# A change to a kernel

A Trainium2 kernel in raw Bass. Each change is traced through the code before it is run; then its result is given, and at the end why.

## The inputs

From the reference program:

~~~python
D_MODEL = 1024
BATCH = 1
SEQ = 1024
DEPTH = 1
DEC_BATCH = 8
DEC_SEQ = 16
PAST_LEN = 128
CHUNK = 64
Q_BLOCK = 128
HEAD_DIM = 64
SB_HEADS = 8
FOX_HEADS = 8
SB_WIDTH = SB_HEADS * HEAD_DIM
FOX_WIDTH = FOX_HEADS * HEAD_DIM
IN_WIDTH = 3 * SB_WIDTH + 3 * FOX_WIDTH + FOX_HEADS
N_GROUPS = 4
EXPERTS_PER_GROUP = 4
N_EXPERTS = N_GROUPS * EXPERTS_PER_GROUP
TOP_K = 2
EXPERT_HIDDEN = 256
N_MOD = 6
RMS_EPS = 1e-6
kernel_name = 'stickbreak_fox_hmoe_stream_step'
_drawn_inputs = setup_inputs
def setup_inputs(seed: int = 0) -> dict:
    key = jax.random.key(seed)
    ks = jax.random.split(key, 32)
    f32 = jnp.float32
    def nrm(k, shape, scale):
        return jax.random.normal(k, shape, f32) * scale
    d = D_MODEL
    return {
        'x_prompt': nrm(ks[0], (BATCH, SEQ, d), 1.0),
        'x_sample': nrm(ks[1], (DEC_BATCH, DEC_SEQ, d), 1.0),
        'cache_sb_k': nrm(ks[2], (DEPTH, DEC_BATCH, SB_HEADS, PAST_LEN, HEAD_DIM), 1.0),
        'cache_sb_v': nrm(ks[3], (DEPTH, DEC_BATCH, SB_HEADS, PAST_LEN, HEAD_DIM), 1.0),
        'cache_fox_k': nrm(ks[4], (DEPTH, DEC_BATCH, FOX_HEADS, PAST_LEN, HEAD_DIM), 1.0),
        'cache_fox_v': nrm(ks[5], (DEPTH, DEC_BATCH, FOX_HEADS, PAST_LEN, HEAD_DIM), 1.0),
        'cache_fox_logf': jax.nn.log_sigmoid(2.0 + nrm(ks[6], (DEPTH, DEC_BATCH, FOX_HEADS, PAST_LEN), 1.0)),
        'c_prompt': nrm(ks[7], (BATCH, d), 1.0),
        'c_sample': nrm(ks[8], (DEC_BATCH, d), 1.0),
        'w_ada': nrm(ks[9], (DEPTH, d, N_MOD * d), d ** -0.5),
        'b_ada': nrm(ks[10], (DEPTH, N_MOD * d), 0.01),
        'g_mix': 1.0 + nrm(ks[11], (DEPTH, d), 0.02),
        'w_in': nrm(ks[12], (DEPTH, d, IN_WIDTH), d ** -0.5),
        'b_f': 2.0 + nrm(ks[13], (DEPTH, FOX_HEADS), 0.1),
        'w_ba': nrm(ks[14], (DEPTH, SB_WIDTH, d), SB_WIDTH ** -0.5),
        'w_bb': nrm(ks[15], (DEPTH, FOX_WIDTH, d), FOX_WIDTH ** -0.5),
        'w_gate': nrm(ks[16], (DEPTH, d, 2 * d), d ** -0.5),
        'b_gate': nrm(ks[17], (DEPTH, 2 * d), 0.01),
        'w_out': nrm(ks[18], (DEPTH, d, d), d ** -0.5),
        'g_moe': 1.0 + nrm(ks[19], (DEPTH, d), 0.02),
        'w_rg': nrm(ks[20], (DEPTH, d, N_GROUPS), d ** -0.5),
        'b_rg': nrm(ks[21], (DEPTH, N_GROUPS), 0.01),
        'w_re': nrm(ks[22], (DEPTH, d, N_EXPERTS), d ** -0.5),
        'b_re': nrm(ks[23], (DEPTH, N_EXPERTS), 0.01),
        'w1': nrm(ks[24], (DEPTH, N_EXPERTS, d, EXPERT_HIDDEN), d ** -0.5),
        'w3': nrm(ks[25], (DEPTH, N_EXPERTS, d, EXPERT_HIDDEN), d ** -0.5),
        'w2': nrm(ks[26], (DEPTH, N_EXPERTS, EXPERT_HIDDEN, d), EXPERT_HIDDEN ** -0.5),
        'g_final': 1.0 + nrm(ks[27], (d,), 0.02),
    }
def setup_inputs(seed=0):
    import zlib
    import numpy as np
    out = dict(_drawn_inputs(seed))
    spreads = {}
    factors = {'b_gate': 22.662,
     'b_rg': 55.438,
     'b_re': 60.634,
     'g_final': 30.141,
     'g_mix': 2.779,
     'cache_fox_logf': 2.843,
     'g_moe': 3.749}
    for name, (base, spread) in spreads.items():
        noise = np.random.default_rng([zlib.crc32(name.encode()), seed]).standard_normal(out[name].shape)
        drawn = base * np.exp(spread * noise) if base else spread * noise
        out[name] = __import__('jax').numpy.asarray(drawn.astype(out[name].dtype))
    for name, factor in factors.items():
        out[name] = (out[name] * factor).astype(out[name].dtype)
    return out
~~~

## The kernel

This version passes the check below. Parts that the changes do not touch are left out, as marked.

~~~python
import concourse.bass as bass
from concourse import mybir
from contextlib import ExitStack
F32 = mybir.dt.float32
F32R = mybir.dt.float32r
BF16 = mybir.dt.bfloat16
I32 = mybir.dt.int32
ACT = mybir.ActivationFunctionType
ALU = mybir.AluOpType
AX = mybir.AxisListType.X
P = 128
D = 1024
KD = D // P
SEQ = 1024
NB, NQ, PAST = 8, 16, 128
T = SEQ + NB * NQ
TT = T // P
CH = 384
NC = T // CH
HD, H = 64, 8
PAIRS = H // 2
PASTS = NB * PAST
SB_Q, SB_K, SB_V = 0, 512, 1024
FX_Q, FX_K, FX_V, FX_F = 1536, 2048, 2560, 3072
NG, EG, NE, EH = 4, 4, 16, 256
SLOT_TILES = 33
SLOTS = SLOT_TILES * P
MASKED = -1.0e30
EPS = 1e-6
class Count:
    def __init__(self, sem, base=0):
        self.sem, self.base, self.n = sem, base, 0
    def inc(self, ins):
        ins.then_inc(self.sem, 1)
        self.n += 1
        return self.value()
    def value(self):
        return self.base + self.n
    def then_wait(self, eng, ins):
        eng.wait_ge(self.sem, self.inc(ins))
def program(nc, x_prompt, x_sample, cache_sb_k, cache_sb_v, cache_fox_k, cache_fox_v, cache_fox_logf,
            c_prompt, c_sample, w_ada, b_ada, g_mix, w_in, b_f, w_ba, w_bb, w_gate, b_gate, w_out,
# ... lines 43 to 45 left out
    ada_d = scratch("ada_d", (6, NB + 1, D))
    qkhi_d = scratch("qkhi_d", (2 * KD, P, T))
    qklo_d = scratch("qklo_d", (2 * KD, P, T))
    kchi_d = scratch("kchi_d", (KD, P, PASTS))
    kclo_d = scratch("kclo_d", (KD, P, PASTS))
    v_d = scratch("v_d", (T, D))
    F_d = scratch("F_d", (H, SEQ + PASTS + P))
    gate_d = scratch("gate_d", (2 * KD, P, T))
    x1_d = scratch("x1_d", (T, D))
    h2_d = scratch("h2_d", (T, D))
    moe_d = scratch("moe_d", (SLOTS, D))
    top = ExitStack()
    def holder(ctx, stage):
        taken = []
        def give_back():
            nc.clear_and_free_semaphores(taken)
            nc.all_engine_barrier()
        def sem(name):
            taken.append(nc.alloc_semaphore(f"{stage}_{name}"))
            return taken[-1]
        if stage != "all":
            ctx.callback(give_back)
        sb = lambda name, shape, dt=F32: ctx.enter_context(nc.sbuf_tensor(f"{stage}_{name}", shape, dt))
        return sb, sem
    with top:
        sb, sem = holder(top, "all")
        ident = sb("ident", [P, P])
        identb = sb("identb", [P, P], BF16)
        ones = sb("ones", [P, P])
        eps = sb("eps", [P, 1])
        vecT = sb("vecT", [P, 2 * KD])
        G = top.enter_context(nc.psum_tensor("G", [P, 6, 512], F32))
        TB = top.enter_context(nc.psum_tensor("TB", [P, 2, 512], F32))
        def stage_pre(hhi, hlo, chi, clo):
            ctx = ExitStack()
# ... lines 81 to 114 stand in the diff
                        r, half = GROUPS[c // 4]
                        if c >= 4:
                            sp.wait_ge(w_lo, c - 3)
                        col = r * D + half * 512
                        sp.dma_start(raw[c % 4][:], w_ada_v[:, 2 * (c % 4):2 * (c % 4) + 2, col:col + 512]).then_inc(w_in_[c % 4], 16)
                    def load_x(t):
                        src = x_prompt[0, t * P:(t + 1) * P, :] if t < TT - 1 else x_sample.rearrange("b i n -> (b i) n")
# ... lines 122 to 135 stand in the diff
                    step.inc(pool.memset(ident[:], 0.0))
                    step.inc(pool.memset(ones[:], 1.0))
                    step.then_wait(pool, pool.memset(eps[:], EPS))
# ... lines 139 to 243 stand in the diff
                            dve.wait_ge(chunk_done, c - 2)
# ... lines 245 to 285 stand in the diff
                sb, sem = holder(ctx, "proj")
                wraw = [sb(f"wraw{j}", [P, KD, P]) for j in range(3)]
                whi = [sb(f"whi{j}", [P, KD, P], F32R) for j in range(2)]
                wlo = [sb(f"wlo{j}", [P, KD, P], F32R) for j in range(2)]
                wvhi = sb("wvhi", [P, KD, 512], F32R)
                wvlo = sb("wvlo", [P, KD, 512], F32R)
                ohi = [sb(f"ohi{j}", [P, T], F32R) for j in range(2)]
                olo = [sb(f"olo{j}", [P, T], F32R) for j in range(2)]
                full = [sb(f"full{j}", [P, T]) for j in range(2)]
                tok = [sb(f"tok{j}", [P, 3 * 512]) for j in range(2)]
                cache = [sb(f"cache{j}", [P, NB, P]) for j in range(2)]
                chi = sb("chi", [P, PASTS], F32R)
                clo = sb("clo", [P, PASTS], F32R)
                bf = sb("bf", [H, 1])
                F = sb("F", [H, SEQ + PASTS + P])
                zero = sb("zero", [H, 1])
                z, e, cl = full[0][0:H, :], full[1][0:H, :], cache[0][0:H].rearrange("h b n -> h (b n)")
                NR = NB + 1
                w_in_ = [sem(f"w_in{j}") for j in range(3)]
                cache_in = [sem(f"cache_in{j}") for j in range(2)]
                bf_in, cl_in, padded = sem("bf_in"), sem("cl_in"), sem("padded")
                w_hi, w_lo, prod_done, ev_act, ev_dve, k_full = (sem("w_hi"), sem("w_lo"), sem("prod_done"), sem("ev_act"), sem("ev_dve"), sem("k_full"))
                k_turned, k_taken, c_turned, c_hi, c_lo = sem("k_turned"), sem("k_taken"), sem("c_turned"), sem("c_hi"), sem("c_lo")
                f_act, f_dve, e_ready, logf_ready, F_ready = sem("f_act"), sem("f_dve"), sem("e_ready"), sem("logf_ready"), sem("F_ready")
                o_out = [sem(f"o_out{j}") for j in range(2)]
                t_out = [sem(f"t_out{j}") for j in range(2)]
                g_out = [sem(f"g_out{j}") for j in range(2)]
                c_out, lf_out = sem("c_out"), sem("lf_out")
                a_in, a_out = [sem(f"a_in{j}") for j in range(2)], [sem(f"a_out{j}") for j in range(2)]
                a_step = sem("a_step")
                block = ctx.enter_context(nc.Block())
                w_v = w_in[0].rearrange("(k p) n -> p k n", p=P)
                wg_v = w_gate[0].rearrange("(k p) n -> p k n", p=P)
                qk = lambda p: [("q", 0, p), ("k", 0, p), ("q", 1, p), ("k", 1, p)]
                units = ([("f",)] + [("v", 0, c) for c in range(3)] + qk(0) + [("v", 1, c) for c in range(3)] +
# ... lines 321 to 326 left out
                def wide_chunk(src, col, c, last_use):
                    return (src[:, 2 * c:2 * c + 2, col:col + 512], wvhi[:, 2 * c:2 * c + 2, :].rearrange("p k n -> p (k n)"),
                            wvlo[:, 2 * c:2 * c + 2, :].rearrange("p k n -> p (k n)"), last_use)
                def add(step, chunk):
                    splits[step].append(len(chunks))
                    chunks.append(chunk)
                def add_col(step, u):
                    kind = units[u]
                    if kind[0] == "f":
                        src, m = w_v[:, :, FX_F:FX_F + H], 0
                    elif kind[0] == "g":
                        src, m = wg_v[:, :, kind[1] * P:(kind[1] + 1) * P], len(ring)
                    else:
                        col = {("q", 0): SB_Q, ("k", 0): SB_K, ("q", 1): FX_Q, ("k", 1): FX_K}[kind[0:2]] + kind[2] * P
                        src, m = w_v[:, :, col:col + P], len(ring)
# ... lines 342 to 344 left out
                    add(step, (src, whi[m % 2][:, :, 0:n], wlo[m % 2][:, :, 0:n], last_use))
                    need[u] = len(chunks)
                add_col(0, 0)
                for c in range(4):
                    add(0, wide_chunk(w_v, SB_V, c, None))
                for u in (1, 2, 3):
                    need[u] = len(chunks)
                for u in range(1, NU):
                    if units[u][0] not in "va":
                        add_col(u, u)
                    if FIRST_COL + 1 <= u < FIRST_COL + 5:
                        add(u, wide_chunk(w_v, FX_V, u - FIRST_COL - 1, FIRST_COL - 1))
# ... lines 357 to 359 left out
                    for ahead in (1, 0):
                        if u + ahead < NU and units[u + ahead][0] == "a":
                            _, r, half = units[u + ahead]
                            last_use = u + ahead - 3 if (r, half) != (2, 0) else FIRST_COL + 6
                            for c in (0, 1) if ahead else (2, 3):
                                add(u, wide_chunk(wa_v, r * D + half * 512, c, last_use))
# ... lines 366 to 376 left out
                V_STORES, K_STORES = lambda c: 16 * (1 + (3 if c < 2 else 2 + NB)), 16 * (2 + NB)
                t_bytes = [V_STORES(x[2]) if x[0] == "v" else K_STORES for x in units if x[0] in "vk"]
                t_before = [[sum(b for i, b in enumerate(t_bytes[:n]) if i % 2 == j) for n in range(len(t_bytes) + 1)] for j in range(2)]
                def banks(u):
                    return G[:, 3 * (u % 2):3 * (u % 2) + 3, :]
                def turned_k(m, part):
                    return (TB[:, 0, :], TB[:, 1, :], TB[:, 0, 0:P])[part]
                @block.gpsimd
                def _(pool):
                    pool.memset(whi[0][:].bitcast(F32), 0.0).then_inc(padded, 1)
                    pool.memset(wlo[0][:].bitcast(F32), 0.0).then_inc(padded, 1)
                    pool.memset(zero[:], 0.0).then_inc(padded, 1)
                @block.sync
                def _(sp):
                    def load(c):
                        if c >= 3:
                            sp.wait_ge(w_lo, c - 2)
                        src, hi, _, _ = chunks[c]
# ... lines 395 to 397 left out
                        sp.dma_start(dst, src).then_inc(w_in_[c % 3], 16)
                    def load_cache(c):
# ... lines 400 to 402 left out
                        src = (cache_fox_k if f else cache_sb_k)[0].rearrange("b h k d -> k h b d")
                        for h in range(2):
                            sp.dma_start(cache[c % 2][:, :, h * HD:(h + 1) * HD], src[:, 2 * p + h]).then_inc(cache_in[c % 2], 16)
                    def store(u):
                        kind = units[u]
                        if kind[0] == "f":
                            sp.wait_ge(logf_ready, 1)
                            sp.dma_start(lf_p[0, 0], z[:, 0:SEQ]).then_inc(lf_out, 16)
                            sp.dma_start(lf_s[0].rearrange("b h i -> h b i"), z[:, SEQ:T].rearrange("h (b i) -> h b i", i=NQ)).then_inc(lf_out, 16)
                            sp.wait_ge(F_ready, 1)
                            sp.dma_start(F_d, F[:]).then_inc(lf_out, 16)
                        elif kind[0] == "v":
# ... lines 415 to 420 left out
                            for i in range(3):
# ... lines 422 to 425 left out
                                else:
                                    for b in range(NB):
                                        sp.dma_start(o_s[0, b].rearrange("h q d -> q h d"),
                                                     tv[b * NQ:(b + 1) * NQ, i, :].rearrange("q (h d) -> q h d", d=HD)).then_inc(t_out[j], 16)
                        elif kind[0] in "qk":
# ... lines 431 to 435 left out
                        elif kind[0] == "a":
                            _, r, half = kind
                            sp.wait_ge(ev_dve, dve_n[u])
                            sp.dma_start(ada_d[r, :, half * 512:(half + 1) * 512], tok[a_n[u] % 2][0:NR, 0:512]).then_inc(a_out[a_n[u] % 2], 16)
# ... lines 440 to 443 left out
                    def store_k(u):
# ... lines 445 to 448 left out
                        kt = tok[j][:, 0:T].rearrange("p (t n) -> p t n", n=P)
# ... lines 450 to 452 left out
                        for b in range(NB):
                            sp.dma_start(o_s[0, b, 2 * p:2 * p + 2].rearrange("h q d -> q h d"),
                                         kt[b * NQ:(b + 1) * NQ, TT - 1, :].rearrange("q (h d) -> q h d", d=HD)).then_inc(t_out[j], 16)
                    def load_bias(u):
                        _, r, half = units[u]
# ... lines 458 to 463 left out
                        col = r * D + half * 512
                        sp.dma_start(stage[0:NR, 512:1024], b_ada[:, col:col + 512].to_broadcast([NR, 512])).then_inc(a_in[a_n[u] % 2], 16)
                        sp.dma_start(stage[0:NR, 1024:1536], g_moe[:, half * 512:(half + 1) * 512].to_broadcast([NR, 512])).then_inc(a_in[a_n[u] % 2], 16)
                    def store_cache(c):
                        sp.wait_ge(c_hi, c + 1)
                        sp.dma_start(kchi_d[c], chi[:].bitcast(F32)).then_inc(c_out, 16)
                        sp.wait_ge(c_lo, c + 1)
                        sp.dma_start(kclo_d[c], clo[:].bitcast(F32)).then_inc(c_out, 16)
# ... lines 472 to 502 left out
                def _(pe):
                    pe.wait_ge(padded, 3)
                    def turn_k(u, part):
# ... lines 506 to 512 left out
                        src = full[m % 2]
                        for b in range(4 * part, min(4 * part + 4, TT)):
                            x = pe.transpose(turned_k(m, part)[:, (b % 4) * P:(b % 4 + 1) * P], src[:, b * P:(b + 1) * P], ident[:])
                        x.then_inc(k_turned, 1)
                    def turn_cache(c):
# ... lines 518 to 520 left out
                        else:
                            pe.wait_ge(c_lo, c)
                        for b in range(NB):
                            x = pe.transpose(TB[:, b // 4, (b % 4) * P:(b % 4 + 1) * P], cache[c % 2][:, b, :], ident[:])
                        x.then_inc(c_turned, 1)
                    for u in range(NU):
                        kind = units[u]
                        g = 3 * (u % 2)
                        pe.wait_ge(w_lo, need[u])
# ... lines 530 to 533 left out
                        for k in range(KD):
                            if kind[0] == "v":
                                for i in range(3):
                                    t = 3 * kind[2] + i
                                    for q, (a, w) in enumerate(((hhi, wvhi), (hhi, wvlo), (hlo, wvhi))):
                                        m = pe.matmul(G[:, g + i, :], a[:, k, t * P:(t + 1) * P], w[:, k, :],
                                                      start=k == 0 and q == 0, stop=k == KD - 1 and q == 2)
                            elif kind[0] == "a":
                                for q, (a, w) in enumerate(((cshi, wvhi), (cshi, wvlo), (cslo, wvhi))):
                                    m = pe.matmul(G[:, g, :], a[:, k, :], w[:, k, :], start=k == 0 and q == 0, stop=k == KD - 1 and q == 2)
# ... lines 544 to 559 left out
                def _(act):
                    def high(c):
# ... lines 562 to 565 left out
                        src = wraw[c % 3][:, :, 0:H] if c == 0 else wraw[c % 3][:]
                        if len(hi.shape) == 2:
                            src = src.rearrange("p k n -> p (k n)")
                        act.activation(hi, src, ACT.Copy).then_inc(w_hi, 1)
                    act.wait_ge(padded, 3)
                    for u in range(NU):
# ... lines 572 to 578 left out
                        if c is not None:
# ... lines 580 to 582 left out
                            act.activation(chi[:].rearrange("p (c n) -> p c n", n=512), TB[:, 0:2, :], ACT.Copy).then_inc(c_hi, 1)
                        if kind[0] != "a":
                            act.wait_ge(prod_done, u + 1)
                        src = banks(u)[:, :, 0:CH]
                        three = lambda b: b[:].rearrange("p (c n) -> p c n", n=CH)
                        if kind[0] == "f":
# ... lines 589 to 593 left out
                            step.then_wait(act, act.activation(e, z, ACT.Abs))
                            step.then_wait(act, act.activation(e, e, ACT.Exp, scale=-1.0))
                            act.activation(e, e, ACT.Ln, bias=1.0).then_inc(e_ready, 1)
                        elif kind[0] == "v":
# ... lines 598 to 600 left out
                            act.activation(tok[n % 2][:].rearrange("p (c n) -> p c n", n=512), banks(u), ACT.Copy).then_inc(ev_act, 1)
                        elif kind[0] in "qk":
                            n = o_n[u] - 1
                            if kind[0] == "k":
# ... lines 605 to 609 left out
                                act.activation(three(full[m % 2]), src, ACT.Copy).then_inc(k_full, 1)
                            if n >= 2:
                                act.wait_ge(o_out[n % 2], 32 * (n // 2))
                            act.activation(three(ohi[n % 2]), src, ACT.Copy, scale=scale_of(kind)).then_inc(ev_act, 1)
                        elif kind[0] == "g":
# ... lines 615 to 620 left out
                            act.activation(three(full[j]), src, ACT.Sigmoid, bias=vecT[:, kind[1]:kind[1] + 1]).then_inc(ev_act, 1)
                @block.vector
                def _(dve):
                    def low(c):
                        _, hi, lo, last_use = chunks[c]
                        dve.wait_ge(w_hi, c + 1)
                        if last_use is not None:
                            dve.wait_ge(prod_done, last_use + 1)
                        src = wraw[c % 3][:, :, 0:H] if c == 0 else wraw[c % 3][:]
                        if len(hi.shape) == 2:
                            src = src.rearrange("p k n -> p (k n)")
                        dve.tensor_tensor(lo, src, hi.bitcast(F32), ALU.subtract).then_inc(w_lo, 1)
                    def forget():
                        step = Count(f_dve)
                        dve.wait_ge(e_ready, 1)
                        dve.scalar_tensor_tensor(z, z, 0.0, e, ALU.min, ALU.subtract).then_inc(logf_ready, 1)
# ... lines 637 to 640 left out
                        for b in range(NB):
                            lo, new = SEQ + b * PAST, SEQ + PASTS + b * NQ
                            step.then_wait(dve, dve.tensor_tensor_scan(F[:, lo:lo + PAST], cl[:, b * PAST:(b + 1) * PAST],
# ... lines 644 to 649 left out
                    for u in range(NU):
# ... lines 651 to 665 left out
                        if c is not None:
                            dve.wait_ge(c_hi, c + 1)
                            if c:
                                dve.wait_ge(c_out, 32 * c)
                            dve.tensor_tensor(clo[:].rearrange("p (c n) -> p c n", n=512), TB[:, 0:2, :],
                                              chi[:].bitcast(F32).rearrange("p (c n) -> p c n", n=512), ALU.subtract).then_inc(c_lo, 1)
                        if kind[0] == "f":
                            forget()
                        elif kind[0] in "qk":
# ... lines 675 to 679 left out
                            dve.scalar_tensor_tensor(three(olo[n % 2]), banks(u)[:, :, 0:CH], scale_of(kind), three(ohi[n % 2].bitcast(F32)),
                                                     ALU.mult, ALU.subtract).then_inc(ev_dve, 1)
                        elif kind[0] == "a":
                            _, r, half = kind
# ... lines 684 to 688 left out
                            ins = dve.tensor_tensor(st[:, 0:512], G[0:NR, 3 * (u % 2), :], st[:, 512:1024], ALU.add)
                            if r == 4:
                                ins.then_inc(a_step, 1)
                                dve.wait_ge(a_step, half + 1)
                                ins = dve.scalar_tensor_tensor(st[:, 0:512], st[:, 0:512], 1.0, st[:, 1024:1536], ALU.add, ALU.mult)
                            ins.then_inc(ev_dve, 1)
        def stage_items(yhi, ylo):
            ctx = ExitStack()
            with ctx:
                sb, sem = holder(ctx, "items")
                both = range(2)
# ... lines 700 to 718 left out
                qk_in = [sem(f"qk_in{f}") for f in both]
                v_in = [sem(f"v_in{f}") for f in both]
# ... lines 721 to 723 left out
                turned, t_taken, pv_done, y_hi, y_lo = sem("turned"), sem("t_taken"), sem("pv_done"), sem("y_hi"), sem("y_lo")
# ... lines 725 to 740 left out
                def _(pool):
# ... lines 742 to 748 left out
                    step.then_wait(pool, pool.memset(SC[:, SEQ:SEQ + 1], 1.0))
                    for f in both:
                        fill = -MASKED if f else MASKED
                        for m in (mdiag[f], mnew[f]):
                            step.then_wait(pool, pool.affine_select(out=m[:], in_=m[:], compare_op=ALU.is_ge, fill=fill, base=0 if f else -1,
                                                                    pattern=[[-1, P]], channel_multiplier=1))
                        v = mnew[f][:].rearrange("p (b i) -> p b i", i=NQ)
                        step.then_wait(pool, pool.affine_select(out=v, in_=v, compare_op=ALU.is_ge, fill=fill, base=0,
                                                                pattern=[[-NQ, NB], [0, NQ]], channel_multiplier=1))
                        step.then_wait(pool, pool.affine_select(out=v, in_=v, compare_op=ALU.is_ge, fill=fill, base=NQ - 1,
                                                                pattern=[[NQ, NB], [0, NQ]], channel_multiplier=-1))
                    def rest(n):
# ... lines 761 to 764 left out
                        pool.tensor_scalar(R[o % 2][:, 0:w], S[n % (AHEAD + 1)][:, 0:w], -1.0, 1.0, ALU.mult, ALU.add).then_inc(r_ready, 1)
                    def normalize(n):
                        s, w = S[n % (AHEAD + 1)], keys(n)
                        pool.wait_ge(inv_ready, n_fx[n + 1])
                        pool.tensor_scalar(s[:, 0:w], s[:, 0:w], ssum[:, n % (AHEAD + 1):n % (AHEAD + 1) + 1], None, ALU.mult).then_inc(fox_ready, 1)
# ... lines 770 to 775 left out
                def _(sp):
                    for k, (f, h) in enumerate(heads):
# ... lines 778 to 781 left out
                        for dst, src in ((qhi, qkhi_d), (qlo, qklo_d)):
                            for half in both:
                                sp.dma_start(dst[f][half * HD:(half + 1) * HD, :].bitcast(F32), src[q_row, a, :]).then_inc(qk_in[f], 16)
# ... lines 785 to 795 left out
                        if h % 2 == 0:
# ... lines 797 to 799 left out
                            src = (cache_fox_v if f else cache_sb_v)[0].rearrange("b h k d -> k h b d")
# ... lines 801 to 874 left out
                def _(act):
# ... lines 876 to 882 left out
                    def weigh(n):
                        w, s = keys(n), n % (AHEAD + 1)
                        src = G[:, slot(n):slot(n) + 2, :].rearrange("p c n -> p (c n)")[:, 0:w]
# ... lines 886 to 889 left out
                    def exponent(n):
                        w, s = keys(n), n % (AHEAD + 1)
                        act.wait_ge(min_ready, n_fx[n + 1])
                        act.activation(S[s][:, 0:w], S[s][:, 0:w], ACT.Exp, bias=mx[:, s:s + 1], scale=-1.0,
                                       accum_out=ssum[:, s:s + 1]).then_inc(exp_ready, 1)
# ... lines 895 to 920 left out
                def _(dve):
# ... lines 922 to 938 left out
                    def least(n):
                        f, h, t = items[n]
                        w, s = keys(n), n % (AHEAD + 1)
                        src = G[:, slot(n):slot(n) + 2, :].rearrange("p c n -> p (c n)")[:, 0:w]
# ... lines 943 to 950 left out
                    def invert(n):
                        s = n % (AHEAD + 1)
                        dve.wait_ge(exp_ready, n_fx[n + 1])
                        dve.reciprocal(ssum[:, s:s + 1], ssum[:, s:s + 1]).then_inc(inv_ready, 1)
# ... lines 955 to 973 left out
        def stage_merge(yhi, ylo, mhi, mlo, oraw):
            ctx = ExitStack()
            with ctx:
                sb, sem = holder(ctx, "merge")
                wraw = [sb(f"mraw{j}", [P, 4, P]) for j in range(4)]
                whi = [sb(f"mwhi{j}", [P, 4, P], F32R) for j in range(4)]
                wlo = [sb(f"mwlo{j}", [P, 4, P], F32R) for j in range(4)]
# ... lines 981 to 984 left out
                w_hi, w_lo, prod_done, m_ready, mix_ready, mix_hi, mix_lo = (sem("mw_hi"), sem("mw_lo"), sem("prod_done"), sem("m_ready"),
# ... lines 986 to 989 left out
                wide = lambda b: b[:].rearrange("p (c n) -> p c n", n=CH)
# ... lines 991 to 1068 left out
        def stage_tail(mhi, mlo, raw, slots, weights, tile_expert, tile_side, token):
            ctx = ExitStack()
            with ctx:
                sb, sem = holder(ctx, "tail")
                whi = sb("whi", [P, KD, D], F32R)
                wlo = sb("wlo", [P, KD, D], F32R)
# ... lines 1075 to 1081 left out
                ss = sb("ss", [P, TT])
                wr = sb("wr", [P, KD, NG + NE])
                bias = sb("bias", [P, NG + NE])
# ... lines 1085 to 1088 left out
                cols = sb("cols", [P, P])
# ... lines 1090 to 1110 left out
                w_hi, w_lo, prod_done, gated, x1_ready, squared, rooted, inverted, scaled, h2_ready = (
                    sem("w_hi"), sem("w_lo"), sem("prod_done"), sem("gated"), sem("x1_ready"), sem("squared"), sem("rooted"), sem("inverted"),
                    sem("scaled"), sem("h2_ready"))
# ... lines 1114 to 1121 left out
                late = lambda t: t // (TT - 1)
# ... lines 1123 to 1125 left out
                def _(sp):
# ... lines 1127 to 1129 left out
                    def load_x(t):
                        if t >= 3:
                            sp.wait_ge(x1_out[t % 3], 16 * (t // 3))
                        src = x_prompt[0, t * P:(t + 1) * P, :] if t < TT - 1 else x_sample.rearrange("b i n -> (b i) n")
                        sp.dma_start(x1[t % 3][:], src).then_inc(x_in[t % 3], 16)
# ... lines 1135 to 1170 left out
                def _(pool):
# ... lines 1172 to 1181 left out
                    step.inc(pool.affine_select(out=tri[:], in_=tri[:], compare_op=ALU.is_ge, fill=1.0, base=0,
                                                pattern=[[-1, P]], channel_multiplier=1))
# ... lines 1184 to 1231 left out
                def _(act):
# ... lines 1233 to 1236 left out
                    def root(t):
                        act.wait_ge(x1_ready, t + 1)
                        if t >= 2:
                            act.wait_ge(logits, t - 1)
                        act.activation(h2T[t % 2][:].rearrange("p k n -> p (k n)"), x1[t % 3][:], ACT.Square, accum_out=ss[:, t:t + 1]).then_inc(squared, 1)
                        act.wait_ge(squared, t + 1)
                        act.activation(ss[:, t:t + 1], ss[:, t:t + 1], ACT.Sqrt, bias=eps[:, 0:1], scale=1.0 / D).then_inc(rooted, 1)
# ... lines 1244 to 1364 left out
        def stage_experts(tile_expert, tile_side, tok):
            ctx = ExitStack()
            with ctx:
# ... lines 1368 to 1409 left out
                def half(b, c):
# ... lines 1411 to 1616 left out
                ss = sb("ss", [P, TT])
# ... lines 1618 to 1623 left out
                    sem("inverted"), sem("o_ready"))
# ... lines 1625 to 1661 left out
                    def root(t):
                        act.wait_ge(x2_ready, t + 1)
                        act.activation(sqd[:], x1[t % NBUF][:], ACT.Square, accum_out=ss[:, t:t + 1]).then_inc(squared, 1)
                        act.wait_ge(squared, t + 1)
                        act.activation(ss[:, t:t + 1], ss[:, t:t + 1], ACT.Sqrt, bias=eps[:, 0:1], scale=1.0 / D).then_inc(rooted, 1)
# ... lines 1667 to 1698 left out
        with nc.sbuf_tensor("cshi", [P, KD, P], F32R) as cshi, nc.sbuf_tensor("cslo", [P, KD, P], F32R) as cslo:
            with nc.sbuf_tensor("hhi", [P, KD, T], F32R) as hhi, nc.sbuf_tensor("hlo", [P, KD, T], F32R) as hlo:
# ... lines 1701 to 1707 left out
        with nc.sbuf_tensor("yhi", [P, KD, T], F32R, side="right") as yhi, nc.sbuf_tensor("ylo", [P, KD, T], F32R, side="right") as ylo:
# ... lines 1709 to 1737 left out
~~~

## The check

Each version is built for the chip and then run in the instruction-level simulator with its race detector on. The run must end, and the outputs must be finite and agree with the reference within bounds. A version can fail by a data race, a semaphore race, a deadlock, NaN or inf, wrong values, a read of memory that it has not written, or a refusal by the build. The simulator fills memory that was never written with NaN and refuses most reads of bytes that still belong to an earlier tile.

## Change 1, to the kernel above

~~~diff
--- before.py
+++ after.py
@@ -81,34 +81,37 @@
             with ctx:
                 sb, sem = holder(ctx, "pre")
                 NR = NB + 1
+                LO = 32
+                W = LO + NR
                 xrow = [sb(f"xrow{t}", [P, D]) for t in range(TT)]
+                xT = sb("xT", [P, KD, T])
                 raw = [sb(f"raw{j}", [P, 2, 512]) for j in range(4)]
                 whi = [sb(f"whi{j}", [P, 2, 512], F32R) for j in range(3)]
                 wlo = [sb(f"wlo{j}", [P, 2, 512], F32R) for j in range(3)]
-                rows = {(r, s): sb(f"row{r}{s}", [P, D]) for r in range(2) for s in range(2)}
+                both = sb("both", [P, KD, W], F32R)
                 crow = sb("crow", [NR, D])
                 csig = sb("csig", [NR, D])
-                ada = [sb(f"ada{j}", [NR, 512]) for j in range(2)]
-                brow = sb("brow", [NR, 2 * D])
-                grow = sb("grow", [NR, D])
-                vrow = sb("vrow", [2 * KD, P])
-                sel = [sb(f"sel{s}", [NR, P]) for s in range(2)]
-                junk = sb("junk", [P, D])
+                ada = [sb(f"ada{j}", [W, 512]) for j in range(2)]
+                adaT = sb("adaT", [P, 2, KD, NR])
+                NV = 2 * KD + 2 * KD + KD
+                vrow = sb("vrow", [NV, P])
+                vec = sb("vec", [P, 3 * KD])
                 ss = sb("ss", [P, TT])
                 c_in, small_in = sem("c_in"), sem("small_in")
                 x_in = [sem(f"x_in{t}") for t in range(TT)]
                 w_in_ = [sem(f"w_in{j}") for j in range(4)]
                 consts, c_sig, c_ready, c_turned, c_hi, c_lo = sem("consts"), sem("c_sig"), sem("c_ready"), sem("c_turned"), sem("c_hi"), sem("c_lo")
-                vec_turned, vec_ready = sem("vec_turned"), sem("vec_ready")
-                w_hi, w_lo, chunk_done, ada_ready, ada_step, spread, row_ready = (sem("w_hi"), sem("w_lo"), sem("chunk_done"), sem("ada_ready"),
-                                                                                  sem("ada_step"), sem("spread"), sem("row_ready"))
-                squared, rooted, inverted, scaled, shifted, turned, hi_ready, lo_ready = (
-                    sem("squared"), sem("rooted"), sem("inverted"), sem("scaled"), sem("shifted"), sem("turned"), sem("hi_ready"), sem("lo_ready"))
+                both_hi, both_lo, vec_turned, vec_ready = sem("both_hi"), sem("both_lo"), sem("vec_turned"), sem("vec_ready")
+                w_hi, w_lo, chunk_done, ada_row, ada_turned, ada_step, ada_ready = (
+                    sem("w_hi"), sem("w_lo"), sem("chunk_done"), sem("ada_row"), sem("ada_turned"), sem("ada_step"), sem("ada_ready"))
+                squared, rooted, inverted, scaled, turned, x_ready, late_step, late_ready, applied, hi_ready, lo_ready = (
+                    sem("squared"), sem("rooted"), sem("inverted"), sem("scaled"), sem("turned"), sem("x_ready"), sem("late_step"), sem("late_ready"),
+                    sem("applied"), sem("hi_ready"), sem("lo_ready"))
                 block = ctx.enter_context(nc.Block())
                 w_ada_v = w_ada[0].rearrange("(k p) n -> p k n", p=P)
-                GROUPS = [(1, 0), (1, 1), (0, 0), (0, 1)]
+                GROUPS = [(1, 0), (0, 0), (1, 1), (0, 1)]
                 NCH = 4 * len(GROUPS)
-                CONSTS = 3 + 2 + 2 + 1 + 1 + 2
+                CONSTS = 3 + 1 + 1 + 3
                 @block.sync
                 def _(sp):
                     def load_w(c):
@@ -122,14 +125,15 @@
                         sp.dma_start(xrow[t][:], src).then_inc(x_in[t], 16)
                     sp.dma_start(crow[0:1, :], c_prompt).then_inc(c_in, 16)
                     sp.dma_start(crow[1:NR, :], c_sample).then_inc(c_in, 16)
-                    sp.dma_start(brow[:], b_ada[:, 0:2 * D].to_broadcast([NR, 2 * D])).then_inc(small_in, 16)
-                    sp.dma_start(grow[:], g_mix.to_broadcast([NR, D])).then_inc(small_in, 16)
-                    sp.dma_start(vrow[:], b_gate[0].rearrange("(a n) -> a n", n=P)).then_inc(small_in, 16)
+                    sp.dma_start(vrow[0:2 * KD, :], b_gate[0].rearrange("(a n) -> a n", n=P)).then_inc(small_in, 16)
+                    sp.dma_start(vrow[2 * KD:4 * KD, :], b_ada[0, 0:2 * D].rearrange("(a n) -> a n", n=P)).then_inc(small_in, 16)
+                    sp.dma_start(vrow[4 * KD:NV, :], g_mix[0].rearrange("(a n) -> a n", n=P)).then_inc(small_in, 16)
+                    load_x(0)
+                    load_x(1)
                     for c in range(NCH):
                         load_w(c)
-                        if c >= 8:
-                            load_x(c - 8)
-                    load_x(TT - 1)
+                        if c % 2 == 1 and c // 2 + 2 < TT:
+                            load_x(c // 2 + 2)
                 @block.gpsimd
                 def _(pool):
                     step = Count(consts)
@@ -139,105 +143,113 @@
                     step.then_wait(pool, pool.affine_select(out=ident[:], in_=ident[:], compare_op=ALU.not_equal, fill=1.0, base=0,
                                                             pattern=[[-1, P]], channel_multiplier=1))
                     step.inc(pool.tensor_copy(identb[:], ident[:]))
+                    step.inc(pool.memset(both[:].bitcast(F32), 0.0))
                     step.inc(pool.memset(chi[:].bitcast(F32), 0.0))
-                    step.inc(pool.memset(clo[:].bitcast(F32), 0.0))
-                    step.inc(pool.memset(sel[0][:], 1.0))
-                    step.then_wait(pool, pool.memset(sel[1][:], 1.0))
-                    step.then_wait(pool, pool.affine_select(out=sel[0][:], in_=sel[0][:], compare_op=ALU.is_ge, fill=0.0, base=0,
-                                                            pattern=[[0, P]], channel_multiplier=-1))
-                    v = sel[1][:].rearrange("p (b i) -> p b i", i=NQ)
-                    step.then_wait(pool, pool.affine_select(out=v, in_=v, compare_op=ALU.is_equal, fill=0.0, base=-1,
-                                                            pattern=[[-1, NB], [0, NQ]], channel_multiplier=1))
-                    for t in range(TT):
-                        s = t // (TT - 1)
-                        if t == 0:
-                            pool.wait_ge(row_ready, 8)
-                        pool.wait_ge(scaled, t + 1)
-                        pool.tensor_tensor(xrow[t][:], xrow[t][:], rows[0, s][:], ALU.add).then_inc(shifted, 1)
+                    step.then_wait(pool, pool.memset(clo[:].bitcast(F32), 0.0))
                 @block.tensor
                 def _(pe):
                     pe.wait_ge(consts, CONSTS)
                     pe.wait_ge(c_ready, 1)
                     for k in range(KD):
-                        m = pe.transpose(TB[:, 0, k * 16:k * 16 + NR], csig[:, k * P:(k + 1) * P], ident[0:NR, 0:NR])
+                        m = pe.transpose(G[:, 4, k * 16:k * 16 + NR], csig[:, k * P:(k + 1) * P], ident[0:NR, 0:NR])
                     m.then_inc(c_turned, 1)
                     pe.wait_ge(small_in, 48)
-                    pe.transpose(TB[:, 1, 0:2 * KD], vrow[:, :], ident[0:2 * KD, 0:2 * KD]).then_inc(vec_turned, 1)
-                    def spread_row(n):
-                        pe.wait_ge(ada_ready, n + 1)
-                        for s in range(2):
-                            if n:
-                                pe.wait_ge(row_ready, 2 * (n - 1) + s + 1)
-                            pe.matmul(G[:, 4 + s, :], sel[s][:], ada[n % 2][:], start=True, stop=True).then_inc(spread, 1)
-                    pe.wait_ge(c_lo, 1)
-                    pe.wait_ge(vec_ready, 1)
+                    pe.transpose(G[:, 5, 0:NV], vrow[:, :], ident[0:NV, 0:NV]).then_inc(vec_turned, 1)
+                    def turn_x(t):
+                        pe.wait_ge(scaled, t + 1)
+                        if t >= 2:
+                            pe.wait_ge(x_ready, t - 1)
+                        for k in range(KD):
+                            m = pe.transpose(G[:, 2 * (t % 2) + k // 4, (k % 4) * P:(k % 4 + 1) * P], xrow[t][:, k * P:(k + 1) * P], ident[:])
+                        m.then_inc(turned, 1)
+                    def turn_ada(n):
+                        pe.wait_ge(ada_row, n + 1)
+                        if n == 0:
+                            pe.wait_ge(vec_ready, 2)
+                        if n >= 2:
+                            pe.wait_ge(ada_ready, n - 1)
+                        for j in range(4):
+                            m = pe.transpose(G[:, 4 + n % 2, j * 64:j * 64 + W], ada[n % 2][:, j * P:(j + 1) * P], ident[0:W, 0:W])
+                        m.then_inc(ada_turned, 1)
+                    pe.wait_ge(both_hi, 1)
+                    pe.wait_ge(both_lo, 1)
                     for c in range(NCH):
                         n = c // 4
                         pe.wait_ge(w_lo, c + 1)
                         if c % 4 == 0 and n >= 2:
-                            pe.wait_ge(ada_ready, n - 1)
+                            pe.wait_ge(ada_row, n - 1)
                         for kk in range(2):
                             k = 2 * (c % 4) + kk
-                            for q, (a, w) in enumerate(((chi, whi), (chi, wlo), (clo, whi))):
-                                m = pe.matmul(TB[:, n % 2, :], a[:, k, :], w[c % 3][:, kk, :], start=k == 0 and q == 0, stop=k == KD - 1 and q == 2)
+                            for q, w in enumerate((whi, wlo)):
+                                m = pe.matmul(TB[0:W, n % 2, :], both[:, k, :], w[c % 3][:, kk, :], start=k == 0 and q == 0, stop=k == KD - 1 and q == 1)
                         m.then_inc(chunk_done, 1)
+                        if c % 2 == 1:
+                            turn_x(c // 2)
                         if c % 4 == 1 and n:
-                            spread_row(n - 1)
-                    spread_row(len(GROUPS) - 1)
-                    for t in range(TT):
-                        pe.wait_ge(shifted, t + 1)
-                        if t >= 2:
-                            pe.wait_ge(hi_ready, t - 1)
-                            pe.wait_ge(lo_ready, t - 1)
-                        for k in range(KD):
-                            m = pe.transpose(G[:, 2 * (t % 2) + k // 4, (k % 4) * P:(k % 4 + 1) * P], xrow[t][:, k * P:(k + 1) * P], ident[:])
-                        m.then_inc(turned, 1)
+                            turn_ada(n - 1)
+                    turn_x(TT - 1)
+                    turn_ada(len(GROUPS) - 1)
                 def banks(t):
                     return G[:, 2 * (t % 2):2 * (t % 2) + 2, :].rearrange("p c (k n) -> p (c k) n", n=P)
+                c_cols = G[:, 4, 0:P].rearrange("p (k n) -> p k n", n=16)[:, :, 0:NR]
                 @block.scalar
                 def _(act):
                     act.wait_ge(c_in, 32)
                     act.activation(csig[:], crow[:], ACT.Sigmoid).then_inc(c_sig, 1)
                     act.wait_ge(consts, CONSTS)
                     act.wait_ge(c_turned, 1)
-                    act.activation(chi[:, :, 0:NR], TB[:, 0, 0:P].rearrange("p (k n) -> p k n", n=16)[:, :, 0:NR], ACT.Copy).then_inc(c_hi, 1)
+                    act.activation(chi[:, :, 0:NR], c_cols, ACT.Copy).then_inc(c_hi, 1)
+                    act.activation(both[:, :, 0:NR], c_cols, ACT.Copy).then_inc(both_hi, 1)
                     def high(c):
                         act.wait_ge(w_in_[c % 4], 16 * (c // 4 + 1))
                         if c >= 3:
                             act.wait_ge(chunk_done, c - 2)
                         act.activation(whi[c % 3][:], raw[c % 4][:], ACT.Copy).then_inc(w_hi, 1)
-                    def take_row(n):
-                        r, half = GROUPS[n]
-                        for s in range(2):
-                            act.wait_ge(spread, 2 * n + s + 1)
-                            act.activation(rows[r, s][:, half * 512:(half + 1) * 512], G[:, 4 + s, :], ACT.Copy).then_inc(row_ready, 1)
+                    def take_ada(n):
+                        act.wait_ge(chunk_done, 4 * n + 4)
+                        if n >= 2:
+                            act.wait_ge(ada_turned, n - 1)
+                        act.activation(ada[n % 2][:], TB[0:W, n % 2, :], ACT.Copy).then_inc(ada_row, 1)
                     def root(t):
                         act.wait_ge(x_in[t], 16)
-                        act.activation(junk[:], xrow[t][:], ACT.Square, accum_out=ss[:, t:t + 1]).then_inc(squared, 1)
+                        act.activation(hlo[:, 0, 0:D], xrow[t][:], ACT.Square, accum_out=ss[:, t:t + 1]).then_inc(squared, 1)
                         act.wait_ge(squared, t + 1)
                         act.activation(ss[:, t:t + 1], ss[:, t:t + 1], ACT.Sqrt, bias=eps[:, 0:1], scale=1.0 / D).then_inc(rooted, 1)
+                    def take_x(t):
+                        act.wait_ge(turned, t + 1)
+                        act.activation(xT[:, :, t * P:(t + 1) * P], banks(t), ACT.Copy).then_inc(x_ready, 1)
+                    root(0)
                     for c in range(NCH):
                         high(c)
-                        if c % 4 == 3 and c >= 7:
-                            take_row(c // 4 - 1)
-                    for t in range(3):
-                        root(t)
-                    take_row(len(GROUPS) - 1)
-                    for t in range(TT):
-                        if t + 3 < TT:
-                            root(t + 3)
-                        act.wait_ge(turned, t + 1)
-                        act.activation(hhi[:, :, t * P:(t + 1) * P], banks(t), ACT.Copy).then_inc(hi_ready, 1)
+                        if c % 2 == 0:
+                            root(c // 2 + 1)
+                        elif c >= 3:
+                            take_x(c // 2 - 1)
+                        if c % 4 == 0 and c:
+                            take_ada(c // 4 - 1)
+                    take_ada(len(GROUPS) - 1)
+                    take_x(TT - 2)
+                    take_x(TT - 1)
+                    act.wait_ge(x_ready, TT)
+                    for k in range(KD):
+                        act.wait_ge(ada_ready, 2 + 2 * (k // 4))
+                        act.activation(xT[:, k, 0:SEQ], xT[:, k, 0:SEQ], ACT.Identity, bias=adaT[:, 0, k, 0:1], scale=adaT[:, 1, k, 0:1]).then_inc(applied, 1)
+                        act.wait_ge(applied, k + 1)
+                        if k % 4 == 0:
+                            act.wait_ge(late_ready, k // 4 + 1)
+                        act.activation(hhi[:, k, :], xT[:, k, :], ACT.Copy).then_inc(hi_ready, 1)
                 @block.vector
                 def _(dve):
                     step = Count(ada_step)
                     dve.wait_ge(c_sig, 1)
                     dve.tensor_tensor(csig[:], csig[:], crow[:], ALU.mult).then_inc(c_ready, 1)
                     dve.wait_ge(c_hi, 1)
-                    dve.tensor_tensor(clo[:, :, 0:NR], TB[:, 0, 0:P].rearrange("p (k n) -> p k n", n=16)[:, :, 0:NR],
-                                      chi[:, :, 0:NR].bitcast(F32), ALU.subtract).then_inc(c_lo, 1)
+                    dve.wait_ge(both_hi, 1)
+                    dve.tensor_tensor(clo[:, :, 0:NR], c_cols, chi[:, :, 0:NR].bitcast(F32), ALU.subtract).then_inc(c_lo, 1)
+                    dve.tensor_tensor(both[:, :, LO:W], c_cols, chi[:, :, 0:NR].bitcast(F32), ALU.subtract).then_inc(both_lo, 1)
                     dve.wait_ge(vec_turned, 1)
-                    dve.tensor_copy(vecT[:], TB[:, 1, 0:2 * KD]).then_inc(vec_ready, 1)
+                    dve.tensor_copy(vecT[:], G[:, 5, 0:2 * KD]).then_inc(vec_ready, 1)
+                    dve.tensor_copy(vec[:], G[:, 5, 2 * KD:NV]).then_inc(vec_ready, 1)
                     def low(c):
                         dve.wait_ge(w_hi, c + 1)
                         if c >= 3:
@@ -245,41 +257,43 @@
                         dve.tensor_tensor(wlo[c % 3][:], raw[c % 4][:], whi[c % 3][:].bitcast(F32), ALU.subtract).then_inc(w_lo, 1)
                     def finish(n):
                         r, half = GROUPS[n]
-                        col = slice(half * 512, (half + 1) * 512)
-                        dve.wait_ge(chunk_done, 4 * n + 4)
-                        if n >= 2:
-                            dve.wait_ge(spread, 2 * (n - 1))
-                        a, b = ada[n % 2], brow[:, r * D + half * 512:r * D + (half + 1) * 512]
+                        dve.wait_ge(ada_turned, n + 1)
+                        src = G[:, 4 + n % 2, 0:4 * 64].rearrange("p (k n) -> p k n", n=64)
+                        a = adaT[:, r, 4 * half:4 * half + 4, :]
+                        wide = [P, 4, NR]
+                        col = lambda first: vec[:, first + 4 * half:first + 4 * half + 4].unsqueeze(2).to_broadcast(wide)
+                        step.then_wait(dve, dve.tensor_tensor(a, src[:, :, 0:NR], col(r * KD), ALU.add))
                         if r == 0:
-                            dve.tensor_tensor(a[:], TB[0:NR, n % 2, :], b, ALU.add).then_inc(ada_ready, 1)
+                            dve.tensor_tensor(a, src[:, :, LO:W], a, ALU.add).then_inc(ada_ready, 1)
                         else:
-                            step.then_wait(dve, dve.tensor_tensor(a[:], TB[0:NR, n % 2, :], b, ALU.add))
-                            dve.scalar_tensor_tensor(a[:], a[:], 1.0, grow[:, col], ALU.add, ALU.mult).then_inc(ada_ready, 1)
-                    def invert(t):
+                            step.then_wait(dve, dve.tensor_tensor(a, src[:, :, LO:W], a, ALU.add))
+                            dve.scalar_tensor_tensor(a, a, 1.0, col(2 * KD), ALU.add, ALU.mult).then_inc(ada_ready, 1)
+                    def scale(t):
                         dve.wait_ge(rooted, t + 1)
                         dve.reciprocal(ss[:, t:t + 1], ss[:, t:t + 1]).then_inc(inverted, 1)
-                    def scale(t):
                         dve.wait_ge(inverted, t + 1)
-                        dve.scalar_tensor_tensor(xrow[t][:], xrow[t][:], ss[:, t:t + 1], rows[1, t // (TT - 1)][:], ALU.mult, ALU.mult).then_inc(scaled, 1)
-                    def low_h(t):
-                        dve.wait_ge(hi_ready, t + 1)
-                        dve.tensor_tensor(hlo[:, :, t * P:(t + 1) * P], banks(t), hhi[:, :, t * P:(t + 1) * P].bitcast(F32), ALU.subtract).then_inc(lo_ready, 1)
-                    dve.wait_ge(small_in, 48)
+                        dve.tensor_scalar(xrow[t][:], xrow[t][:], ss[:, t:t + 1], None, ALU.mult).then_inc(scaled, 1)
+                    def late(half):
+                        cols = xT[:, 4 * half:4 * half + 4, SEQ:T].rearrange("p k (b i) -> p k b i", i=NQ)
+                        of = lambda r: adaT[:, r, 4 * half:4 * half + 4, 1:NR].unsqueeze(3).to_broadcast([P, 4, NB, NQ])
+                        dve.wait_ge(ada_ready, 2 + 2 * half)
+                        dve.wait_ge(x_ready, TT)
+                        dve.tensor_tensor(cols, cols, of(1), ALU.mult).then_inc(late_step, 1)
+                        dve.wait_ge(late_step, half + 1)
+                        dve.tensor_tensor(cols, cols, of(0), ALU.add).then_inc(late_ready, 1)
                     for c in range(NCH):
                         low(c)
-                        if c % 4 == 1 and c >= 5:
+                        if c % 2 == 0:
+                            scale(c // 2)
+                        if c % 4 == 2 and c >= 6:
                             finish(c // 4 - 1)
+                    scale(TT - 1)
+                    late(0)
                     finish(len(GROUPS) - 1)
-                    for t in range(3):
-                        invert(t)
-                    dve.wait_ge(row_ready, 4)
-                    for t in range(TT + 2):
-                        if t < TT:
-                            scale(t)
-                        if t + 3 < TT:
-                            invert(t + 3)
-                        if t >= 2:
-                            low_h(t - 2)
+                    late(1)
+                    for k in range(KD):
+                        dve.wait_ge(hi_ready, k + 1)
+                        dve.tensor_tensor(hlo[:, k, :], xT[:, k, :], hhi[:, k, :].bitcast(F32), ALU.subtract).then_inc(lo_ready, 1)
         def stage_project(hhi, hlo, cshi, cslo):
             ctx = ExitStack()
             with ctx:
~~~

### Trace

1. The hunks in order.
- Buffers: adds `xT`, `both` [128,8,41], `adaT` and `vec`. `ada` becomes [41,512] and `vrow` [40,128]. `rows`, `brow`, `grow`, `sel`, `junk` go.
- Names: semaphores are renamed, `GROUPS` is reordered, `CONSTS` is 8.
- Sync: `vrow` in three DMAs; x loads interleave with weights.
- Pool: clears `both`; the selectors and shift adds go.
- PE: condition transposes in G bank 4, vectors in bank 5, x in banks 0-3, ada in 4/5, products in `TB[0:W]`.
- ACT: fills `both`, `ada`, `xT`; scales and shifts the prompt, makes `hhi`.
- DVE: fills `both` from column 32, `vec`, `adaT`; scales rows, applies sample modulation, makes `hlo`.

2. Space, in bytes per partition. `hhi`+`hlo` 73728; condition splits 8192; top tensors 512+256+512+64, and `eps` rounded to 32, is 1376. Subtotal 83296. `xrow` 36864 and `xT` 36864 give 157024; `raw` 16384 gives 173408; `whi`,`wlo` 24576 give 197984; `both` 1312 gives 199296; `crow`,`csig` 8192 give 207488; `ada` 4096 gives 211584; `adaT` 576, `vrow` 512, `vec` 96 and `ss` rounded to 64 give 212832. The Trainium skill's SBUF page puts usable space at about 208 KiB, which is 212992. It fits at 32-byte rounding; the margin is thin and "about" leaves some doubt.

3. Constants. Pool increments: ident, ones, eps (3), select (4), `identb` (5), `both`, `chi`, `clo` (8). This equals `CONSTS`. ACT waits for 8 before writing `chi` or `both`, and DVE waits `c_hi` and `both_hi`, so the clears precede every partial write.

4. Vectors. 16+16+8 = 40 rows arrive under `small_in` 48. The transpose uses `ident[0:40,0:40]` into bank 5. `vecT` takes 0:16 and `vec` takes 16:40: shift bias at 0, scale bias at 8, gain at 16. `col(r * KD)` and `col(2 * KD)` match that layout.

5. Condition split. `c_cols` strides 16 and takes 9, as the transposes wrote. Could ACT and DVE touch bank 4 together? DVE waits `both_hi` 1, after both ACT reads. PE returns to bank 4 only in `turn_ada(0)`, after `both_lo` and `vec_ready` 2, increments of later DVE instructions in its strict FIFO. The missing `c_lo` wait on PE removes no needed edge, since PE no longer reads `clo`; the later stage reads it after the stage's block and barrier.

6. Products. `both[:, k, :]` holds high in columns 0:9, zero in 9:32, low in 32:41. The output is [41,512], one bank, starting at partition 0. `start` comes at k=0,q=0 and `stop` at k=7,q=1. Rows 0:9 plus 32:41 give the full product, low times low included. Is a 41-column float32r stationary legal? Its step is element-aligned; the Trainium skill states no evenness rule for it. All 41 PSUM rows are written, so `TB[0:W]` reads nothing stale.

7. TB reuse. Group 2 waits `ada_row` 1 and group 3 waits `ada_row` 2: precisely the ACT read of the same bank. `take_ada(2)` waits `ada_turned` 1 before overwriting `ada[0]`; `take_ada(3)` waits 2. Both are enough.

8. Ada turning. Four blocks at 64-column steps, 41 wide, occupy 0:233 of the bank. `finish` reads 0:9 and 32:41 of each. The first add writes `a` and waits on `ada_step`; the second adds the low part; for r=1 another wait comes before `(a+1)*g`. Only one PSUM input occurs per instruction. `turn_ada(2)` waits `ada_ready` 1 and `turn_ada(3)` waits 2, closing banks 4 and 5. `turn_ada(1)` reuses bank 5, covered by the earlier `vec_ready` 2.

9. Rows, first trips. ACT: root(0), high(0), root(1), high(1), high(2), root(2), high(3), take_x(0), high(4), root(3), take_ada(0). DVE: low(0), scale(0), low(1), low(2), scale(1), low(3). PE: chunks 0 and 1, then turn_x(0) on `scaled` 1. high(3) needs `chunk_done` 1 and take_x(0) needs `turned` 1; both precede anything depending on high(4). take_ada(0) needs chunk 3, whose `w_lo` 4 follows high(3). No cycle forms. x row 3 is queued after weight chunk 3, which needs no `w_lo` wait.

10. Middle trip. After chunk 5 PE does turn_x(2), with `scaled` 3 from DVE c=4 and `x_ready` 1, then turn_ada(0) on `ada_row` 1. DVE finish(0) at c=6 waits `ada_turned` 1, while ACT needs only `chunk_done` 4 for high(6). take_ada(1) at ACT c=8 needs chunk 7, whose low(7) follows finish(0). After chunk 9 turn_x(4) needs `x_ready` 3, given by take_x(2) at c=7. Progress continues.

11. Last trips. root(8) is at c=14 and take_x(6) at c=15. After chunk 15, turn_x(7) needs `x_ready` 6 and turn_x(8) needs 7; each comes from an earlier ACT operation. turn_x(8) precedes turn_ada(3), so the DVE's late(0), waiting for `x_ready` 9, does not block `ada_turned` 4. ACT take_ada(3) needs chunk 16 and `ada_turned` 2, already past. finish(3) then releases late(1).

12. Modulation. Half 0 comes from groups 0,1, half 1 from groups 2,3, so `2 + 2 * half` is right. Does finish(3) clash with ACT reading `adaT`? ACT k=0..3 reads columns 0..3 while finish(3) writes 4..7; k=4 waits 4. DVE late touches `xT` 1024:1152 and ACT the first 1024. The broadcast [128,4,8,16] has three free dimensions, which the three 3-D patterns hold. Sample column 1+b covers 16 rows, matching the flattened input.

13. Final split. Each k waits `applied` k+1, and `late_ready` 1 at k=0 and 2 at k=4, before `hhi` reads the full 1152 columns. DVE waits `hi_ready` k+1 before subtracting. Square dumps into `hlo[:, 0, 0:D]`; each dump is followed by `act.wait_ge(squared, t + 1)`, all ahead of `hi_ready` 1, and k=0 overwrites it wholly. No junk survives.

14. Weighing. Reordering multiply by reciprocal, then scale, then shift keeps the same mathematics. The riskiest new access is `hhi` reading the sample columns changed by DVE; `act.wait_ge(late_ready, k // 4 + 1)` closes it. The remaining doubts are the thin space margin and the odd float32r width. Neither becomes a fault from the printed lines, so a pass is expected.

Verdict before the run: it passes the check (chance of passing: 79 in 100).

### Result

The version passed the check. It also gave the right result on a Trainium2 chip.

## Why change 1 passed

A near version failed with a data race:

~~~text
PsumBankConflict: PSUM bank conflict (core 0): DVE READ(G) and the earlier Activation READ(G) both use PSUM bank 4, partitions 0-31, and nothing orders them: the earlier instruction is Activation instruction #3 and engine DVE is only synchronized with Activation instructions through #2.
Prior Instruction I-325 : ACT Activation out=[dt.float32r@pre_both_set:[[328, 128], [41, 8], [1, 9]]] in=[dt.float32@G_set+2048:[[3072, 128], [16, 8], [1, 9]], 0, 1, 0] func=ActivationFunctionType.Copy  update:S[pre_both_hi]++1
[cut]
~~~

From that version to this one:

~~~diff
--- before.py
+++ after.py
@@ -231,4 +231,5 @@
                     take_x(TT - 2)
                     take_x(TT - 1)
+                    act.wait_ge(x_ready, TT)
                     for k in range(KD):
                         act.wait_ge(ada_ready, 2 + 2 * (k // 4))
@@ -244,4 +245,5 @@
                     dve.tensor_tensor(csig[:], csig[:], crow[:], ALU.mult).then_inc(c_ready, 1)
                     dve.wait_ge(c_hi, 1)
+                    dve.wait_ge(both_hi, 1)
                     dve.tensor_tensor(clo[:, :, 0:NR], c_cols, chi[:, :, 0:NR].bitcast(F32), ALU.subtract).then_inc(c_lo, 1)
                     dve.tensor_tensor(both[:, :, LO:W], c_cols, chi[:, :, 0:NR].bitcast(F32), ALU.subtract).then_inc(both_lo, 1)
~~~

The most exposed place is PSUM bank 4 at the start. ACT reads `c_cols` twice, first into `chi` (`c_hi`), then into `both[:, :, 0:NR]` (`both_hi`). DVE then reads the same bank for `clo` and for the low columns of `both`. The wait on `c_hi` covers only ACT's first read.

The line `dve.wait_ge(both_hi, 1)` holds DVE back until the second read has completed. Without it the near version stopped: DVE READ(G) against Activation instruction #3, whose output is `pre_both_set` and whose update is `S[pre_both_hi]++1`, with DVE synchronized only through #2. Those are the sigmoid, `chi` and `both` instructions in order. The message does not print the DVE instruction; likely it is the `clo` subtraction, the first DVE read after `c_hi`.

The rule comes from the message and from the Trainium skill's PSUM page: two different engines on one bank and one 32-partition quadrant need an order, even when both only read. The page reports errors and wrong data on trn2 for a ScalarE read beside a VectorE read. The near version on a chip: not run.

In the kernel before this change, ACT read the condition columns only once, into `chi`, so `c_hi` alone ordered DVE's read.

The trace in hindsight. The forecast was right. Step 5 decided it: it asked whether ACT and DVE could touch bank 4 together and closed that with `both_hi`. Step 14 ranked a different access as riskiest, the `hhi` read closed by `late_ready`. Step 11 says "take_ada(3) needs chunk 16"; the wait is `chunk_done` 16, met by chunk 15, the last of 16. The other numbers recount correctly, the 212832-byte total included. The build and the chip run settle the doubts about the thin space margin and the 41-column float32r operand for this shape. Only the calls of the stages, which steps 2 and 5 take for granted, stand in left-out lines.

To carry over. When a change adds a second ACT read of a PSUM bank and 32-partition quadrant that DVE also reads, check that DVE is ordered after the last ACT read, here by its wait on `both_hi`, and not only after the one whose data it needs.
